# A change to a kernel

A Trainium2 kernel in raw Bass. Each change is traced through the code before it is run; then its result is given, and at the end why.

## The inputs

From the reference program:

~~~python
D_MODEL = 1024
BATCH = 1
SEQ = 128
DEPTH = 4
DEC_BATCH = 1
DEC_SEQ = 128
PAST_LEN = 128
GRID_W = 64
MIXER_KINDS = ('attn', 'mlstm', 'gla')
N_MIXERS = 3
EPS = 1e-6
ATT_HEADS = 16
ATT_KV_HEADS = 4
ATT_GROUP = ATT_HEADS // ATT_KV_HEADS
HEAD_DIM = D_MODEL // ATT_HEADS
WINDOW = 128
Q_BLOCK = 128
ROPE_BASE = 10000.0
MLSTM_HEADS = 8
MLSTM_DK = D_MODEL // MLSTM_HEADS
MLSTM_DV = 2 * D_MODEL // MLSTM_HEADS
MLSTM_CHUNK = 64
CONV_W = 3
GLA_HEADS = 4
GLA_DK = D_MODEL // 2 // GLA_HEADS
GLA_DV = D_MODEL // GLA_HEADS
GLA_GATE_RANK = 16
GLA_TAU = 16.0
GLA_CHUNK = 16
N_EXPERTS = 16
N_GROUPS = 4
EXPERTS_PER_GROUP = N_EXPERTS // N_GROUPS
TOP_K = 2
D_EXPERT = D_MODEL // 2
kernel_name = 'hybrid_dit_attn_mlstm_gla_moe_step'
~~~

The reference program's inputs, by name, type and shape:

~~~text
x_prompt: float32 [1, 128, 1024]
x_sample: float32 [1, 128, 1024]
cache_k_0: float32 [1, 128, 4, 64]
cache_v_0: float32 [1, 128, 4, 64]
state_mlstm_C_1: float32 [1, 2, 8, 256, 128]
state_mlstm_n_1: float32 [1, 2, 8, 128]
state_mlstm_m_1: float32 [1, 2, 8]
state_gla_S_2: float32 [1, 2, 4, 128, 256]
cache_k_3: float32 [1, 128, 4, 64]
cache_v_3: float32 [1, 128, 4, 64]
c: float32 [1, 1024]
c_ctx: float32 [1024]
w_mod: float32 [4, 1024, 6144]
b_mod: float32 [4, 6144]
norm1_g: float32 [4, 1024]
norm2_g: float32 [4, 1024]
final_g: float32 [1024]
router_w: float32 [1024, 16]
router_b: float32 [16]
moe_wg: float32 [4, 16, 1024, 512]
moe_wu: float32 [4, 16, 1024, 512]
moe_wd: float32 [4, 16, 512, 1024]
attn0_w_qkv: float32 [1024, 1536]
attn0_sink: float32 [16]
attn0_w_o: float32 [1024, 1024]
mlstm1_w_in: float32 [1024, 6176]
mlstm1_b_gates: float32 [32]
mlstm1_conv: float32 [3, 2048]
mlstm1_norm_g: float32 [2048]
mlstm1_w_out: float32 [2048, 1024]
gla2_w_in: float32 [1024, 3072]
gla2_w_a1: float32 [2, 1024, 16]
gla2_w_a2: float32 [2, 16, 512]
gla2_b_a: float32 [2, 512]
gla2_norm_g: float32 [1024]
gla2_w_out: float32 [1024, 1024]
attn3_w_qkv: float32 [1024, 1536]
attn3_sink: float32 [16]
attn3_w_o: float32 [1024, 1024]
~~~

## The kernel

This version passes the check below. Parts that the changes do not touch are left out, as marked.

~~~python
from contextlib import ExitStack
import numpy as np
import concourse.bass as bass
from concourse import mybir
F32 = mybir.dt.float32
I32 = mybir.dt.int32
ALU = mybir.AluOpType
ACT = mybir.ActivationFunctionType
AX = mybir.AxisListType
P = 128
D = 1024
T = 128
N2 = 2 * T
KD = D // P
# ... lines 15 to 19 left out
NE, NG, EPG = 16, 4, 4
FE = 512
SLOTS = 64
NPAIR = NE // 2
# ... lines 24 to 63 left out
    add("code_e", np.broadcast_to(np.tile(np.arange(16.0), 3), (P, 48)))
# ... lines 65 to 141 left out
STEP = {name: (sem, i + 1) for sem, names in STEPS.items() for i, name in enumerate(names)}
def program(nc, I, O):
    with ExitStack() as ctx:
        def sb(name, shape, dt=F32):
            return ctx.enter_context(nc.sbuf_tensor(name, shape, dt))
        sems = {}
        def S(name):
            name = STEP[name][0] if name in STEP else name
            if name not in sems:
                sems[name] = ctx.enter_context(nc.semaphore(name))
            return sems[name]
        PS = ctx.enter_context(nc.psum_tensor("PS", [P, 8, 512], F32))
# ... lines 154 to 157 left out
        HS = sb("HS", [P, 2, KD, N2])
        H, SQ = HS[:, 0], HS[:, 1]
# ... lines 160 to 162 left out
        RW = sb("RW", [P, KD, NE])
# ... lines 164 to 169 left out
        IDX = sb("IDX", [P, NPAIR], I32)
# ... lines 171 to 173 left out
        arena = sb("arena", [P, ARN])
# ... lines 175 to 188 left out
        def sm(at, *shape):
            return shaped(small[:, at:at + int(np.prod(shape))], shape)
        def c_(name):
            a, b = CONST[name]
            return CN[:, a:b]
        def prm(name, n, off=0):
            return PRM[:, PR[name] + off:PR[name] + off + n]
        def bank(b, lo=0, hi=512):
            return PS[:, b, lo:hi]
# ... lines 198 to 204 left out
        ident, ones = c_("ident"), c_("ones")
        BANKS = ((4, 5), (6, 7))
        XR = ar(0, 2, 1024)
        PT = ar(4096, 3, P)
        HT = ar(0, 2, 1024)
        OH = ar(4096, 2, NPAIR, 2, SLOTS)
# ... lines 211 to 214 left out
        WTS = ar(2048, 2, 320)
# ... lines 216 to 218 left out
        RT = ar(7680, 1920)
# ... lines 220 to 279 left out
        def serial(eng):
            count = {}
            def run(ins, sem):
                sem = STEP[sem][0] if sem in STEP else sem
                ins.then_inc(S(sem), 1)
                count[sem] = count.get(sem, 0) + 1
                eng.wait_ge(S(sem), count[sem])
            return run
        def wait(eng, sem, v):
            if not isinstance(v, int) or v > 0:
                eng.wait_ge(S(sem), v)
# ... lines 291 to 349 left out
        def _(sp):
            def load(n):
# ... lines 352 to 354 left out
                if BEHIND[n] is not None:
# ... lines 356 to 358 left out
            for l in range(DEPTH):
# ... lines 360 to 374 left out
                sp.wait_ge(S("ht"), 4 * (l + 1))
                load(n + SPARE - 1)
                for q in range(SPARE + RING, 3 * NE):
                    load(n + q)
                n += 3 * NE
                sp.wait_ge(S("gather"), 2 * NPAIR * (l + 1))
# ... lines 381 to 385 left out
                with sp.If(nx > 0):
                    for j in range(3):
                        wait(sp, *used(n - RING - SPARE + j))
                    with sp.Fori(0, nx) as i:
                        e = sp.value_load(EXI[0:1, bass.ds(i, 1)], min_val=0, max_val=NE - 1)
                        sp.wait_ge(S("x_down"), before + i)
                        for j, w in enumerate(("wg", "wu", "wd")):
                            sp.dma_start(slot_view(w, SLOT[n - RING - SPARE + j]), expert_weights(w, l, e, "(k p)" if w == "wd" else "(p k)")).then_inc(S(f"x_landed{j}"), 16)
                sp.wait_ge(S("x_down"), before + nx)
            sp.wait_ge(S("down"), 2 * NPAIR * DEPTH)
            sp.dma_start(FG, I["final_g"].partition_broadcast(P)).then_inc(S("load_b"), 16)
            for s, y in enumerate(("y_prompt", "y_sample")):
# ... lines 398 to 403 left out
        def _(pool):
# ... lines 405 to 415 left out
            pool.dma_start(RW[:], I["router_w"].rearrange("(k p) n -> p k n", p=P)).then_inc(S("load_g"), 16)
            def rows(l):
                pool.wait_ge(S("idx"), l + 1)
                pool.wait_ge(S("rows"), 32 * (l + 1))
                for p in range(1, NPAIR):
                    pool.wait_ge(S("gather"), 2 * NPAIR * l + 2 * max(p - 1, 1))
                    pool.indirect_dma_start(HT[:, p % 2], None, HR, bass.IndirectOffsetOnAxis(IDX[:, p:p + 1], 0),
                                            bounds_check=N2 - 1, oob_is_err=False).then_inc(S(f"slot_rows{p % 2}"), 16)
            rows(0)
# ... lines 425 to 430 left out
            rows(1)
# ... lines 432 to 435 left out
            rows(2)
            rows(3)
        @block.scalar
        def _(act):
            run = serial(act)
            A = nc.scalar.activation
            def load(dst, src, sem):
                act.dma_start(dst, src).then_inc(S(sem), 16)
# ... lines 444 to 459 left out
            for a, l in enumerate((0, 3)):
# ... lines 461 to 467 left out
                act.wait_ge(S("mod_rows"), ORDER.index(MODS[g][-1]) + 1)
                run(A(MP[g], bank(7), ACT.Copy), "mod_sb")
            eps1 = c_("eps")[0:1]
            def norm(n):
                run(A(sm(636, 1)[0:1], eps1, ACT.Sqrt), "scalar")
                for k in range(KD):
                    act.wait_ge(S("x"), KD * (n + 1) - KD + k + 1)
                    run(A(SQ[:, k], X[:, k], ACT.Square), "sq")
                act.wait_ge(S("sumsq"), n + 1)
# ... lines 477 to 482 stand in the diff
            def attention(a, l):
                load(CK[:, :, 0], I[f"cache_k_{l}"][0], "load_ck")
                load(CK[:, :, 1], I[f"cache_k_{l}"][0], "load_ck")
                load(VX[:, 1, :, 0:HD], I[f"cache_v_{l}"][0], "load_ck")
                for m in range(2):
                    act.wait_ge(S("a_k"), 2 * a + m + 1)
                    run(A(KR[:, m], bank(m, 0, N2), ACT.Copy), "a_k_sb")
                act.wait_ge(S("a_kv"), 2 * a + 1)
# ... lines 491 to 496 left out
                run(A(sm(636, 1)[0:1], eps1, ACT.Exp), "scalar")
# ... lines 498 to 519 left out
                kd = PS[:, 0:2].rearrange("p b (j n) -> p (b j) n", j=2)
# ... lines 521 to 534 left out
            def mlstm():
# ... lines 536 to 569 left out
                for q in range(4):
# ... lines 571 to 574 left out
                    for j in range(4):
                        c = 8 * d + 4 * hg + j
                        for s in range(2):
                            rows = bank(4 + 2 * (q % 2) + j // 2, N2 * (j % 2) + T * s, N2 * (j % 2) + T * s + T)
                            run(A(mW[:, s, d, 4 * hg + j], rows, ACT.Exp, bias=mCOL[:, s, c:c + 1]), "l_w")
                    for m in range(4 * q, 4 * q + 4):
                        act.wait_ge(S("l_o"), m + 1)
                        run(A(mO[:, m], bank(m % 2, 0, N2), ACT.Sigmoid), "l_o_sb")
# ... lines 583 to 595 left out
                def first(h):
# ... lines 597 to 608 left out
                def root(half):
                    run(A(mRT[:, :, 4 * half:4 * half + 4], mSS[:, :, 4 * half:4 * half + 4], ACT.Sqrt, bias=c_("eps"), scale=1.0 / MDV), "l_root")
# ... lines 611 to 617 left out
                first(0)
                lead(1, (1,))
                first(1)
                first(2)
                second(0)
                first(3)
                run(A(sm(636, 1)[0:1], eps1, ACT.Sqrt), "scalar")
# ... lines 625 to 627 left out
                first(4)
                second(2)
                first(5)
                second(3)
                root(0)
                first(6)
                scaled(0)
                second(4)
                first(7)
# ... lines 637 to 645 left out
                run(A(mJ[0:8], PS[0:8, 4, 0:N2], ACT.Copy), "l_n_sb")
# ... lines 647 to 649 left out
            def gla():
                after(act, "g_u")
                run(A(gU, PS[0:64, 4, 0:N2], ACT.Copy), "g_u_sb")
# ... lines 653 to 690 left out
                run(A(sm(636, 1)[0:1], eps1, ACT.Sqrt), "scalar")
# ... lines 692 to 695 left out
                def root(half):
                    run(A(gRT[:, :, 2 * half:2 * half + 2], gSS[:, :, 2 * half:2 * half + 2], ACT.Sqrt, bias=c_("eps"), scale=1.0 / GDV), f"g_root{half}")
# ... lines 698 to 700 left out
                        run(A(gZ[:, s, 2 * half], bank(2 * half, GDV * s, GDV * s + GDV), ACT.Copy, scale=gRN[:, s, 2 * half:2 * half + 1]), "g_za")
                squares(0)
                squares(1)
                root(0)
                squares(2)
                scaled(0)
                squares(3)
                root(1)
                scaled(1)
# ... lines 710 to 717 stand in the diff
                    rows = HT[:, b // 2].rearrange("t (k p) -> t p k", k=KD)[:, 64 * (b % 2):64 * (b % 2) + 64]
                    run(A(rows, bank(b).rearrange("t (p k) -> t p k", k=KD), ACT.Copy), "ht_sb")
                    if b % 2:
                        load(HR[P * (b // 2):P * (b // 2) + P], HT[:, b // 2], "rows")
                def evac(dst, src, func, sem, value):
                    A(dst, src, func).then_inc(S(sem), 1)
                    act.wait_ge(S(sem), value)
                def wts(n, par, b):
                    act.wait_ge(S("turn_w"), n + 1)
                    evac(WTS[:, par, 0:N2], bank(b, 0, N2), ACT.Copy, "wts", n + 1)
                def pair(n, par, more=True, first=False):
# ... lines 729 to 735 stand in the diff
                    for j in range(2):
                        act.wait_ge(S("down"), 2 * n + j + 1)
                        evac(YS[:, 512 * j:512 * j + 512], bank(here[j]), ACT.Copy, "ys", 2 * n + j + 1)
                n0 = NPAIR * l
                wts(n0, 0, 2)
                pair(n0, 0, first=True)
                pair(n0 + 1, 1)
                with act.Fori(1, NPAIR // 2 - 1) as i:
# ... lines 744 to 767 left out
            run(A(sm(636, 1)[0:1], eps1, ACT.Sqrt), "scalar")
            for j, (s, c) in enumerate(((0, 0), (1, 0), (0, 1), (1, 1))):
# ... lines 770 to 772 left out
            run(A(YR, YSS[:, :, 0], ACT.Sqrt, bias=c_("eps"), scale=1.0 / D), "y_root")
        @block.tensor
        def _(pe):
            mm, tp = pe.matmul, pe.transpose
            def group(out, pairs, sem=None, first=True, final=True):
                pairs = list(pairs)
                for i, (a, b) in enumerate(pairs):
                    ins = mm(out, a, b, start=first and i == 0, stop=final and i == len(pairs) - 1)
                if sem:
                    ins.then_inc(S(sem), 1)
# ... lines 783 to 790 left out
            for j in range(3):
                ins = tp(bank(4, P * j, P * j + P), PT[:, j], ident)
            ins.then_inc(S("prmT"), 1)
            pe.wait_ge(S("load_x"), 32)
            for b in range(4):
                for k in (2 * b, 2 * b + 1):
                    for s in range(2):
                        ins = tp(bank(b, N2 * (k % 2) + T * s, N2 * (k % 2) + T * s + T), XR[:, s, P * k:P * k + P], ident)
                ins.then_inc(S("xT"), 1)
            after(pe, "cs")
            def mod_rows(g, i):
                l, c = MODS[g][i]
                w = landed(pe, POS["mod", l, c])
                for k in range(KD):
                    r = 32 * (k % 4)
                    ins = mm(PS[r:r + 32, 7, :], CS[:, k, 30 - 2 * i:62 - 2 * i], w[:, k], start=(i == 0 and k < 4), stop=(i == len(MODS[g]) - 1 and k >= 4))
# ... lines 807 to 810 left out
            def mod_cols(g):
                n = 2 * len(MODS[g])
                pe.wait_ge(S("mod_sb"), g + 1)
                for j in range(4):
                    ins = mm(bank(7, n * j, n * j + n), MP[g][:, P * j:P * j + P], c_("fold")[:, 0:n], start=True, stop=True)
# ... lines 816 to 823 left out
            def warm(n):
                for _ in range(n):
                    mm(bank(6, 0, N2), ident, c_("slot1"), start=True, stop=True)
# ... lines 827 to 829 left out
            def attention(a, l):
                w = landed(pe, POS["qkv", l, 2])
                for m in range(2):
                    for k in range(KD):
                        if m == 0:
                            h_ready(2 * l, k)
                        ins = mm(bank(m, 0, N2), w[:, k, P * m:P * m + P], H[:, k], start=(k == 0), stop=(k == KD - 1))
                    ins.then_inc(S("a_k"), 1)
                group(bank(2), [(H[:, k, 0:T], w[:, k]) for k in range(KD)], "a_kv")
                group(bank(3, 0, 256), [(H[:, k, T:N2], w[:, k, 256:512]) for k in range(KD)], "a_kv")
                if l == 0:
                    mod_run(1, 0, 4)
                def query(m, half):
# ... lines 843 to 845 left out
                    for k in range(4 * half, 4 * half + 4):
                        ins = mm(bank(5 + m % 2, 0, N2), w[:, k, P * (m % 4):P * (m % 4) + P], H[:, k], start=(k == 0), stop=(k == KD - 1))
                    if half:
                        ins.then_inc(S("a_q"), 1)
                def rotate(m):
                    pe.wait_ge(S("a_q_sb"), 8 * a + m + 1)
                    mm(bank(5 + m % 2, N2, N2 + T), c_("rot"), QT[:, m, T:N2], start=True, stop=True).then_inc(S("a_q"), 1)
# ... lines 853 to 860 left out
                def turn_probs(m):
                    pe.wait_ge(S("a_exp"), 5 * (8 * a + m + 1))
                    for j in range(2):
                        for part in range(3):
                            ins = tp(bank(2 * (m % 2) + j, T * part, T * part + T), PBUF[:, j, T * part:T * part + T], ident)
# ... lines 866 to 937 left out
            def out_proj(sem, base, n0, src, r, begun=0):
                for c in range(2):
                    w = landed(pe, n0 + c)
                    for m in range(4 * c, 4 * c + 4):
# ... lines 942 to 944 left out
                        group(bank(m % 4, 0, N2), list(zip(tile(w, m % 4), [src[:, k] for k in range(KD)]))[k0:], sem, first=(k0 == 0))
            def mlstm():
# ... lines 947 to 971 left out
                def columns():
                    rows = [mRM[0:40, 0, 0:T], mRM[0:40, 0, T:N2], mEM[0:40, 0:T], mEM[0:40, T:N2], mSC[0:40, T:N2], mROW[0:40, 2, 0:T]]
# ... lines 974 to 1077 left out
                for c in range(2):
                    for r in range(2):
                        w = landed(pe, POS["mout", 1, (c, r)])
                        for m in range(4):
# ... lines 1082 to 1099 left out
                            if c == 1 and r == 1 and m == 0:
                                pe.wait_ge(S("l_c_sb"), 5)
                                for h in range(MH):
                                    ins = mm(PS[0:8, 4, 0:N2], c_("win")[:, 40 - h:48 - h], mKW[:, h].rearrange("p a b -> p (a b)"), start=(h == 0), stop=(h == MH - 1))
                                ins.then_inc(S("l_n"), 1)
            def gla():
                pe.wait_ge(S("load_a"), 32)
                for k in range(KD):
                    h_ready(4, k)
                    ins = mm(PS[0:64, 4, 0:N2], WA1[:, k], H[:, k], start=(k == 0), stop=(k == KD - 1))
                ins.then_inc(S("g_u"), 1)
                def qk(c):
                    w = landed(pe, POS["gin", 2, c])
                    for m in range(4):
                        wait(pe, "g_qk_sb", 4 * c + m - 3)
                        group(bank(m, 0, N2), zip(tile(w, m), [H[:, k] for k in range(KD)]), "g_qk")
# ... lines 1116 to 1129 left out
                for i in range(4):
# ... lines 1131 to 1134 left out
                    group(bank(i), [(H[:, k, T * s:T * s + T], w[:, k]) for k in range(KD)], "g_v")
# ... lines 1136 to 1138 left out
                def turn_keys(u):
                    after(pe, "g_sm")
                    wait(pe, "g_kt_sb", u)
                    for j in range(4):
                        ins = tp(bank(6, P * j, P * j + P), gSD[:, 4 * u + j], ident)
# ... lines 1144 to 1150 left out
                for i in range(2 * NB):
# ... lines 1152 to 1154 left out
                    group(bank(4 + i % 2, 0, N2), zip(tile(w, i % 4), [H[:, k] for k in range(KD)]), "g_r")
# ... lines 1156 to 1161 left out
                    for hs in range(8):
                        ins = mm(PS[GB * blk:GB * blk + GB, 2 * d + hs // 4, T * (hs % 4):T * (hs % 4) + T],
# ... lines 1164 to 1175 left out
                def turn_scores(c):
                    after(pe, f"g_am{c + 1}")
                    for j in range(4):
                        ins = tp(bank(4 + c, T * j, T * j + T), gT0[:, 4 * c + j], ident)
# ... lines 1180 to 1188 left out
                def turn_back(half):
                    pe.wait_ge(S("g_za"), 2 * half + 2)
                    pe.wait_ge(S("g_zv"), 2 * half + 2)
                    for h in (2 * half, 2 * half + 1):
                        for j in range(2):
                            for s in range(2):
                                ins = tp(bank(4 + h, N2 * j + T * s, N2 * j + T * s + T), gZ[:, s, h, P * j:P * j + P], ident)
# ... lines 1196 to 1212 left out
                for r in range(2):
                    pe.wait_ge(S("g_on"), 4 * r + 4)
                    for m in ((2, 3, 0, 1), (0, 1, 2, 3))[r]:
                        if r == 0 and m == 0:
                            pe.wait_ge(S("g_s_sb"), 4)
                        ins = group(bank(m, 0, N2), [(w[:, k, P * m:P * m + P], gOG[:, k]) for k in range(4 * r, 4 * r + 4)], None, first=(r == 0), final=(r == 1))
                        if r:
                            ins.then_inc(S("g_y"), 1)
                w = landed(pe, POS["gout", 2, 1])
                for m in range(4):
                    pe.wait_ge(S("x"), KD * 5 + m + 1)
                    group(bank(m, 0, N2), zip(tile(w, m), [gOG[:, k] for k in range(KD)]), "g_y")
            def moe(l):
                n0 = POS["wg", l, 0]
                n = 2 * l + 1
                if l == 0:
# ... lines 1229 to 1244 stand in the diff
                mm(bank(5, NE, 2 * NE), ones, M[:, 0], start=False, stop=True)
                mm(PS[0:1, 5, 32:48], ones[:, 0:1], M[:, 0], start=True, stop=False)
                mm(PS[0:1, 5, 32:48], ones[:, 0:1], M[:, 1], start=False, stop=True).then_inc(S("rank"), 1)
                pe.wait_ge(S("ht_sb"), 4 * (l + 1))
                def pick(out, rows, onehot, first, final):
                    return mm(out, rows, onehot, start=first, stop=final, skip_group_check=True)
                def gather(banks, sem):
                    for k in range(KD):
                        for s in range(2):
                            ins = pick(bank(banks[k // 4], P * (k % 4), P * (k % 4) + P), HT[:, s, P * k:P * k + P],
                                       PB[:, s].rearrange("p e t -> p (e t)"), s == 0, s == 1)
                        if k in (3, 7):
                            ins.then_inc(S(sem), 1)
                def turn_x(banks, par, sem):
                    for k in range(KD):
                        ins = tp(bank(banks[k // 4], P * (k % 4), P * (k % 4) + P), HT[:, par, P * k:P * k + P], ident)
# ... lines 1261 to 1277 stand in the diff
                            ins = mm(PS[64 * e:64 * e + 64, b, :], XG[:, k, 64 * e:64 * e + 64], w[:, k], start=(k == 0), stop=(k == KD - 1))
                    ins.then_inc(S(sem), 1)
                def turn_h(b, sem):
                    for f in range(4):
                        ins = tp(bank(b, P * f, P * f + P), HID[:, P * f:P * f + P], ident)
                    ins.then_inc(S(sem), 1)
                def down(ws, j, b):
                    for f in range(4):
                        for e, w in enumerate(ws):
                            ins = mm(PS[64 * e:64 * e + 64, b, :], HTS[:, f, 64 * e:64 * e + 64], w[:, f, 512 * j:512 * j + 512], start=(f == 0), stop=(f == 3))
                    return ins
                def scatter(par, sem=None, first=False, ts=range(8)):
                    for t in ts:
                        ins = pick(bank(t // 2, N2 * (t % 2), N2 * (t % 2) + N2), YS[:, P * t:P * t + P], WTS[:, par, 0:N2],
                                   first and t % 2 == 0, True)
                        if sem and t % 2:
                            ins.then_inc(S(sem), 1)
                def pair(n, par, i, first=False, more=True):
                    here, there = BANKS[par], BANKS[1 - par]
                    pe.wait_ge(S("xg"), 2 * n + 1)
                    def turned_rows():
                        pe.wait_ge(S(f"slot_rows{1 - par}"), 8 * i + (48 * l + 8 if par else 64 * l + 16))
# ... lines 1300 to 1306 stand in the diff
                            if i == 1:
                                pe.wait_ge(S("idx"), l + 1)
                            pe.wait_ge(S("ys"), 2 * n)
                            scatter(1 - par, first=(i == 1), ts=range(6))
                    if more and not first:
                        turned_rows()
                    pe.wait_ge(S("hid"), n + 1)
                    turn_h(here[0], "turn_h")
                    if not first:
                        scatter(1 - par, first=(i == 1), ts=range(6, 8))
                    if more:
                        pe.wait_ge(S("pw"), 4 * n + (4 * l + 12))
                        turn_w(here[1], "turn_w")
                    if more and first:
                        turned_rows()
                    pe.wait_ge(S("hts"), n + 1)
                    ws = [landed(pe, n0 + 6 * i + 4 + e) for e in range(2)]
                    down(ws, 0, here[0]).then_inc(S("down"), 1)
                    if more:
                        pe.wait_ge(S("wts"), n + 2)
                    down(ws, 1, here[1]).then_inc(S("down"), 1)
                q0 = NPAIR * l
# ... lines 1329 to 1333 left out
                pair(q0, 0, 0, first=True)
                for i in range(1, NPAIR):
                    pair(q0 + i, i % 2, i, more=(i + 1 < NPAIR))
# ... lines 1337 to 1341 left out
                with pe.If(nx > 0):
                    with pe.Fori(0, nx) as i:
# ... lines 1344 to 1351 left out
                        for j, w in enumerate(("wg", "wu")):
                            pe.wait_ge(S(f"x_landed{j}"), 16 * before + 16 * i)
                            w = slot_view(w, SLOT[n0 + 39 + j])
                            for k in range(KD):
                                for y in range(2):
                                    ins = mm(PS[64 * y:64 * y + 64, 6 + j, 0:256], XG[:, k, 64 * y:64 * y + 64], w[:, k, 256 * y:256 * y + 256], start=(k == 0), stop=(k == KD - 1))
                            ins.then_inc(S("x_t"), 1)
                        pe.wait_ge(S("x_v"), x_step(before, i, "x_hid"))
                        for f in range(2):
                            ins = tp(bank(4, P * f, P * f + P), HID[:, P * f:P * f + P], ident)
# ... lines 1362 to 1365 left out
                        for f in range(4):
                            for c in range(2):
                                ins = mm(PS[64 * c:64 * c + 64, 5, :], HTS[:, f % 2, 64 * (f // 2):64 * (f // 2) + 64], wd[:, f, 512 * c:512 * c + 512], start=(f == 0), stop=(f == 3))
# ... lines 1369 to 1371 left out
                        for t in range(4):
                            for c in range(2):
                                ins = pick(bank(2 * c + t // 2, N2 * (t % 2), N2 * (t % 2) + N2), YS[64 * c:64 * c + 64, P * t:P * t + P], WTS[64 * c:64 * c + 64, 0, 0:N2], False, True)
# ... lines 1375 to 1390 left out
            for k in range(KD):
                pe.wait_ge(S("x"), KD * 2 * DEPTH + k + 1)
                for s in range(2):
                    ins = tp(bank(4 + 2 * s + k // 4, P * (k % 4), P * (k % 4) + P), X[:, k, T * s:T * s + T], ident)
# ... lines 1395 to 1397 left out
        def _(v):
            run = serial(v)
            tt, ts, stt = v.tensor_tensor, v.tensor_scalar, v.scalar_tensor_tensor
# ... lines 1401 to 1409 left out
            def mods(g):
                v.wait_ge(S("mod_cols"), g + 1)
                n = len(MODS[g])
                rows = bank(7, 0, 8 * n).rearrange("p (j c s) -> p c j s", j=4, s=2)
                for l, lo, hi, at, scales in mod_parts(g):
                    m = MC[:, l % 2].rearrange("p (c j s) -> p c j s", j=4, s=2)[:, lo:hi]
                    bias = prm("bm", 4 * (hi - lo), 48 * l + 4 * lo).rearrange("p (c j) -> p c j", j=4)
                    run(tt(m, rows[:, at:at + hi - lo], last(bias, 2), ALU.add), "mod")
# ... lines 1418 to 1420 left out
            def norm(n, l=None, vec=None):
# ... lines 1422 to 1424 left out
                def xn(k):
                    tt(H[:, k], X[:, k], RS[:, 1], ALU.mult).then_inc(S("xn"), 1)
# ... lines 1427 to 1431 left out
                for k in range(KD):
                    if n and k + 1 < KD:
                        xn(k + 1)
                    if l is not None:
                        v.wait_ge(S("xn"), KD * n + k + 1)
                        ts(H[:, k, T:N2], H[:, k, T:N2], mod_col(l, vec + 1, k, 1), mod_col(l, vec, k, 1), ALU.mult, ALU.add).then_inc(S("h1"), 1)
            def residual(sem, base, l, vec, src, each=1):
                for m in range(KD):
                    v.wait_ge(S(sem), base + m // each + 1)
# ... lines 1441 to 1496 left out
            def mlstm():
# ... lines 1498 to 1508 left out
                def both(dst, src, init, op1, ones_=ones):
                    for d in range(2):
                        for s in range(2):
                            rows = slice(32 * d, 32 * d + 8)
# ... lines 1513 to 1580 left out
                def scale(half):
                    v.wait_ge(S("l_root"), half + 1)
                    run(v.reciprocal(mRN[:, :, 4 * half:4 * half + 4], mRT[:, :, 4 * half:4 * half + 4]), "l_rn")
                    for h in range(4 * half, 4 * half + 4):
                        run(ts(mZ[1][:, h], mZ[1][:, h], mRN[:, 1, h:h + 1], None, ALU.mult), "l_zs1")
# ... lines 1586 to 1610 left out
            def gla():
                for d in range(2):
                    v.wait_ge(S("g_z"), d + 1)
                    for h in range(GH):
                        run(ts(gLA[:, d, 2 * h:2 * h + 2], bank(4 + (4 * d + h) // 2 % 3, N2 * (h % 2), N2 * (h % 2) + N2).rearrange("p (s t) -> p s t", s=2),
# ... lines 1616 to 1626 left out
                for d in range(2):
                    b32 = gB[:, d].rearrange("p a (i t) -> p (a i) t", t=GB)
                    run(tt(gQI[:, d].rearrange("p a (i t) -> p (a i) t", t=GB), b32, b32[:, :, GB // 2:GB // 2 + 1].broadcast_to([P, 8 * NB, GB]), ALU.subtract), "g_qd")
                def diff(i):
                    d, blk, lo, hi = gla_block(i)
                    ref = gB[:, d, :, GB * blk + GB // 2:GB * blk + GB // 2 + 1].broadcast_to([P, 8, hi - lo])
# ... lines 1633 to 1639 left out
                for i in range(2 * NB):
# ... lines 1641 to 1652 left out
                    if i == 0:
                        for e in range(2):
                            bcx = gB[:, e].rearrange("p (h s) t -> p h s t", s=2)[:, :, 0]
                            t = T - 1 if e == 0 else 0
                            run(tt(gSD[:, 4 * e:4 * e + 4], bcx[:, :, t:t + 1].broadcast_to([P, 4, T]), bcx, ALU.subtract), "g_sd")
# ... lines 1658 to 1661 left out
                    if i == 4:
                        for c in range(2):
                            run(tt(gAM[:, 4 * c:4 * c + 4], bank(c).rearrange("p (j t) -> p j t", j=4), mid(c_("ge"), 4), ALU.mult), "dve" if c == 0 else "g_am0")
# ... lines 1665 to 1669 left out
                for c in range(2):
                    g = gT0[:, 4 * c:4 * c + 4]
                    run(tt(g, bank(2 + c).rearrange("p (j t) -> p j t", j=4), mid(c_("le"), 4), ALU.mult), "dve")
# ... lines 1673 to 1677 left out
                def scaled(half):
# ... lines 1679 to 1681 left out
                    for s in range(2):
                        run(ts(gZ[:, s, h], bank(h, GDV * s, GDV * s + GDV), gRN[:, s, h:h + 1], None, ALU.mult), "g_zv")
# ... lines 1684 to 1689 left out
                scaled(1)
                gated(0)
                gated(1)
                residual("g_y", 0, 2, 2, lambda m: bank(m % 4, 0, N2))
            def moe(l):
                def two(at, n=NE):
                    return RT[:, at:at + 2 * n].rearrange("p (s e) -> p s e", s=2)
                def flat(at, n):
                    return RT[:, at:at + n]
# ... lines 1699 to 1704 stand in the diff
                    c = RT[:, at:at + 32 * src.shape[1]].rearrange("p (g i j) -> p g i j", g=src.shape[1], i=4)
                    rows, other = last(src, 4), src.unsqueeze(2).broadcast_to([P, src.shape[1], 4, 4])
                    first = c_("first").rearrange("p (i j) -> p i j", i=4).unsqueeze(1).broadcast_to([P, src.shape[1], 4, 4])
                    go(tt(c[:, :, :, 4:8], other, rows, ALU.is_equal))
                    go(tt(c[:, :, :, 0:4], other, rows, ALU.is_gt))
                    go(tt(c[:, :, :, 4:8], c[:, :, :, 4:8], first, ALU.mult))
                    return c
                g4 = RT[:, 288:320].rearrange("p (g e) -> p g e", e=EPG)
                n4, m4, v4 = [RT[:, at:at + 32].rearrange("p (g e) -> p g e", e=EPG) for at in (512, 544, 576)]
                go(v.tensor_reduce(n4, beaten(928, g4), AX.X, ALU.add))
                go(stt(v4, n4, 1.5, g4, ALU.is_lt, ALU.mult))
                go(ts(m4, n4, 1.5, None, ALU.is_lt))
                gs, ng = flat(608, 8).rearrange("p (s g) -> p s g", s=2), flat(616, 8).rearrange("p (s g) -> p s g", s=2)
                go(v.tensor_reduce(flat(608, 8), v4, AX.X, ALU.add))
                go(v.tensor_reduce(ng, beaten(1184, gs), AX.X, ALU.add))
                go(stt(RT[:, 384:416].rearrange("p (g e) -> p g e", e=EPG), last(flat(616, 8), EPG), 0.5, m4, ALU.is_lt, ALU.mult), "routed")
                go(tt(cmb, M, sc, ALU.mult))
                ws = flat(800, 2)
                go(v.tensor_reduce(ws, cmb, AX.X, ALU.add))
                go(v.reciprocal(ws, ws))
                go(tt(cmb, cmb, last(ws, NE), ALU.mult))
                v.wait_ge(S("rank"), l + 1)
                go(stt(rk, bank(5, 0, 2 * NE).rearrange("p (s e) -> p s e", s=2), 1.0, M, ALU.add, ALU.mult))
                cnt = RT[0:1, 804:820]
                go(v.tensor_copy(cnt, PS[0:1, 5, 32:48]))
                S1 = c_("slot1")
                def slots(e, s, y, lo, weighted):
                    r, c = [t[:, s, e:e + 1] if isinstance(e, int) else t[:, s, bass.ds(e, 1)] for t in (rk, cmb)]
                    if weighted:
                        return ts(WB[:, s, y], lo, r, c, ALU.is_equal, ALU.mult)
                    return ts(PB[:, s, y], lo, r, None, ALU.is_equal)
                def weights(p, n):
                    wait(v, "turn_w", n)
                    for j in range(4):
                        slots(p + NPAIR * (j // 2), j % 2, j // 2, S1[:, 0:SLOTS], True).then_inc(S("pw"), 1)
                    v.wait_ge(S("pw"), 4 * n + (4 * l + 8))
                def onehot(s):
                    e = rk[:, s].rearrange("t (y p) -> t p y", y=2)[:, 1:NPAIR]
                    at = S1[:, 0:SLOTS].unsqueeze(1).unsqueeze(1).broadcast_to([P, NPAIR - 1, 2, SLOTS])
                    go(tt(OH[:, s, 1:NPAIR], at, last(e, SLOTS), ALU.is_equal), "onehot")
                def copy(dst, src, sem, value):
                    v.tensor_copy(dst, src).then_inc(S(sem), 1)
                    v.wait_ge(S(sem), value)
# ... lines 1748 to 1755 left out
                def pair(n, par, more=True):
                    here, there = BANKS[par], BANKS[1 - par]
                    v.wait_ge(S("up"), 2 * n + 2)
                    v.wait_ge(S("silu"), n + 1)
                    tt(by_k(HID), row(SG), row(bank(here[1])), ALU.mult).then_inc(S("hid"), 1)
                    v.wait_ge(S("hid"), n + 1)
                    v.wait_ge(S("turn_h"), n + 1)
                    copy(HTS, bank(here[0]).rearrange("p (f t) -> p f t", f=4), "hts", n + 1)
                    if more:
                        xg(n + 1, there)
                n0 = NPAIR * l
                for j in range(4):
                    slots(NPAIR * (j // 2), j % 2, j // 2, S1[:, 0:SLOTS], False).then_inc(S("pw"), 1)
# ... lines 1769 to 1772 left out
                onehot(0)
                onehot(1)
                fl, cu = RT[0:1, 832:880], RT[0:1, 880:928]
                for b in range(3):
                    go(ts(RT[0:1, 832 + 16 * b:848 + 16 * b], cnt, 64.0 * (b + 1), None, ALU.is_gt), "dve")
                go(v.tensor_tensor_scan(cu, ones[0:1, 0:48], fl, 0.0, ALU.mult, ALU.add), "dve")
                go(tt(fl, fl, cu, ALU.mult), "dve")
                eq = RT[0:1, 1024:1408].rearrange("p (j i) -> p j i", j=8)
# ... lines 1781 to 1789 stand in the diff
                    go(v.memset(cum, 0.0), "dve")
# ... lines 1791 to 1800 stand in the diff
                weights(3, n0 + 3)
                with v.Fori(1, NPAIR // 2 - 1) as i:
                    pair(2 * i + n0, 0)
                    weights(2 * i + 2, 2 * i + (n0 + 2))
                    pair(2 * i + (n0 + 1), 1)
                    weights(2 * i + 3, 2 * i + (n0 + 3))
                pair(n0 + 6, 0)
                pair(n0 + 7, 1, False)
                nx = v.value_load(EXI[0:1, 16:17], min_val=0, max_val=8)
                before = v.value_load(EXI[0:1, 17:18], min_val=1, max_val=64)
                with v.If(nx > 0):
                    with v.Fori(0, nx) as i:
                        e = v.value_load(EXI[0:1, bass.ds(i, 1)], min_val=0, max_val=NE - 1)
# ... lines 1814 to 1816 left out
                        for j in range(4):
                            if j < 2:
                                ins = slots(e, j, 0, at, False)
                            else:
                                r, c = [t[:, j - 2, bass.ds(e, 1)] for t in (rk, cmb)]
                                ins = ts(WB[:, j - 2], mid(at, 2), r, c, ALU.is_equal, ALU.mult)
# ... lines 1823 to 1825 left out
                        for j, (sem, count) in enumerate((("x_v", x_step(before, i, "x_wts")), ("x_v", x_step(before, i, "x_half")))):
                            copy(XG[:, 4 * j:4 * j + 4].rearrange("p k (y t) -> p k y t", y=2), bank(4, 256 * j, 256 * j + 256).rearrange("p (k t) -> p k t", k=4).unsqueeze(2).broadcast_to([P, 4, 2, 64]), sem, count)
                        v.wait_ge(S("x_t"), x_step(before, i, "x_turn_w"))
                        copy(WTS[:, 0, 0:N2], bank(5, 0, N2), "x_v", x_step(before, i, "x_xg"))
# ... lines 1830 to 1866 left out
    I = {k[3:]: nc.dram_tensor(k, a.shape, F32, kind="ExternalInput").ap() for k, a in arrays.items()}
# ... lines 1868 to 1871 left out
~~~

## The check

Each version is built for the chip and then run in the instruction-level simulator with its race detector on. The run must end, and the outputs must be finite and agree with the reference within bounds. A version can fail by a data race, a semaphore race, a deadlock, NaN or inf, wrong values, a read of memory that it has not written, or a refusal by the build. The simulator fills memory that was never written with NaN and refuses most reads of bytes that still belong to an earlier tile. The race detector takes semaphore waits and drains, with what follows from them, as order. Queue order serves between TensorE's matmuls and transposes, except in the row-tile case below; on another engine it does not order a compute instruction's write after an earlier compute instruction's read, whatever the distance. It also counts as data races, when nothing orders them, two engines on one PSUM bank and 32-partition quadrant, reads included; two matmuls from different row tiles of one tiling mode into one bank and quadrant; and two Pool instructions in which different Q7 cores both read or both write the same 16 partitions, the cores being counted from each operand's start partition. A wait on an engine's compute instruction covers its earlier compute instructions. Most reads of SBUF or PSUM bytes last written under another tensor's name are refused, padding included.

## Change 1, to the kernel above

~~~diff
--- before.py
+++ after.py
@@ -477,6 +477,8 @@
                 run(A(RS[:, 0], bank(7 if n else 5, 0, N2), ACT.Sqrt, bias=c_("eps"), scale=1.0 / D), "root")
             def affine(n, l, v):
                 act.wait_ge(S("mod"), mod_done(l if v == 0 else l + 1))
+                if v:
+                    run(A(sm(636, 1)[0:1], eps1, ACT.Sigmoid), "scalar")
                 for k in range(KD):
                     act.wait_ge(S("xn"), KD * n + k + 1)
                     run(A(H[:, k, 0:T], H[:, k, 0:T], ACT.Identity, bias=mod_col(l, v, k, 0), scale=mod_col(l, v + 1, k, 0)), "h0")
@@ -710,8 +712,7 @@
                 state(2, 0)
                 state(3, 1)
             def moe(l):
-                run(A(RT[0:1, 480:481], eps1, ACT.Sigmoid), "scalar")
-                act.wait_ge(S("logit"), l + 1)
+                act.wait_ge(S("logit"), 2 * (l + 1))
                 run(A(RT[:, 256:288].rearrange("p (s e) -> p s e", s=2), PS[:, 4:6, 0:NE], ACT.Sigmoid), "score")
                 for b in range(4):
                     act.wait_ge(S("ht"), 4 * l + b + 1)
@@ -729,7 +730,7 @@
                     here = BANKS[par]
                     act.wait_ge(S("up"), 2 * n + 1)
                     if first:
-                        act.wait_ge(S("slot_id"), l + 1)
+                        act.wait_ge(S("slot_id"), 2 * l + 1)
                     evac(SG, bank(here[0]), ACT.Silu, "silu", n + 1)
                     if more:
                         wts(n + 1, 1 - par, here[1])
@@ -1229,16 +1230,21 @@
                     pe.wait_ge(S("load_g"), 16 * 11)
                 for k in range(KD):
                     h_ready(n, k)
-                    for s in range(2):
-                        ins = mm(bank(4 + s, 0, NE), H[:, k, T * s:T * s + T], RW[:, k], start=(k == 0), stop=(k == KD - 1))
+                    ins = mm(PS[0:NE, 5, N2:512], RW[:, k], H[:, k], start=(k == 0), stop=(k == KD - 1))
                 ins.then_inc(S("logit"), 1)
+                def rows(s, c):
+                    for k in range(4 * c, 4 * c + 4):
+                        ins = tp(bank(2 * s + c, P * (k % 4), P * (k % 4) + P), H[:, k, T * s:T * s + T], ident)
+                    ins.then_inc(S("ht"), 1)
+                rows(0, 0)
+                pe.wait_ge(S("routed"), 2 * l + 1)
                 for s in range(2):
-                    for c in range(2):
-                        for k in range(4 * c, 4 * c + 4):
-                            ins = tp(bank(2 * s + c, P * (k % 4), P * (k % 4) + P), H[:, k, T * s:T * s + T], ident)
-                        ins.then_inc(S("ht"), 1)
+                    ins = mm(bank(4 + s, 0, NE), RT[0:NE, T * s:T * s + T], ident[0:NE, 0:NE], start=True, stop=True)
+                ins.then_inc(S("logit"), 1)
+                for s, c in ((0, 1), (1, 0), (1, 1)):
+                    rows(s, c)
                 warm(WARM[2])
-                pe.wait_ge(S("routed"), l + 1)
+                pe.wait_ge(S("routed"), 2 * (l + 1))
                 M = RT[:, 384:416].rearrange("p (s e) -> p s e", s=2)
                 mm(bank(5, 0, NE), c_("lt"), M[:, 0], start=True, stop=True)
                 mm(bank(5, NE, 2 * NE), c_("lt"), M[:, 1], start=True, stop=False)
@@ -1261,17 +1267,26 @@
                         if k in (3, 7):
                             ins.then_inc(S(sem), 1)
                 def slot_id():
-                    pe.wait_ge(S("onehot"), 2 * (l + 1))
-                    for p in range(1, NPAIR):
+                    pe.wait_ge(S("onehot"), 3 * l + 2)
+                    for h in range(2):
                         for s in range(2):
-                            ins = mm(bank(3, p, p + 1), OH[:, s, p].rearrange("t y n -> t (y n)"), c_("tid")[:, s:s + 1], start=(s == 0), stop=(s == 1))
+                            for g in range(4):
+                                number = c_("tid")[:, s:s + 1].broadcast_to([P, 32])
+                                ins = mm(PS[32 * g:32 * g + 32, 3, P * h:P * h + P], number, OH[:, s, min(1 + 2 * g + h, NPAIR - 1)].rearrange("t y n -> t (y n)"), start=(s == 0), stop=(s == 1))
+                    ins.then_inc(S("slot_id"), 1)
+                def turn_id():
+                    pe.wait_ge(S("onehot"), 3 * l + 3)
+                    for h in range(2):
+                        ins = mm(bank(3, N2 + 4 * h, N2 + 4 * h + 4), WTS[:, 1, P * h:P * h + P], ident[:, 0:P:32], start=True, stop=True)
                     ins.then_inc(S("slot_id"), 1)
                 def turn_w(b, sem):
                     for s in range(2):
                         ins = tp(bank(b, T * s, T * s + T), WB[:, s].rearrange("p e t -> p (e t)"), ident)
                     ins.then_inc(S(sem), 1)
-                def up(ws, b, sem, ready=None):
+                def up(ws, b, sem, ready=None, between=None):
                     for k in range(KD):
+                        if between is not None and k == 1:
+                            between()
                         if ready is not None and k == KD // 2:
                             pe.wait_ge(S("xg"), ready)
                         for e, w in enumerate(ws):
@@ -1300,7 +1315,7 @@
                         turn_x(there, 1 - par, "gather")
                     for g in range(2):
                         ws = [landed(pe, n0 + 6 * i + 2 * g + e) for e in range(2)]
-                        up(ws, here[g], "up", 2 * n + 2 if g == 0 else None)
+                        up(ws, here[g], "up", 2 * n + 2 if g == 0 else None, turn_id if first and g else None)
                         if first and g == 0:
                             slot_id()
                         if not first and g == 0:
@@ -1699,6 +1714,8 @@
                 def go(ins, sem="dve"):
                     run(ins, sem)
                 sc, sel, M, cmb, rk = two(256), two(288), two(384), two(416), two(448)
+                v.wait_ge(S("logit"), 2 * l + 1)
+                go(v.tensor_copy(RT[0:NE, 0:N2], PS[0:NE, 5, N2:512]), "routed")
                 v.wait_ge(S("score"), l + 1)
                 go(tt(sel, sc, mid(RB[:, :], 2), ALU.add))
                 def beaten(at, src):
@@ -1781,9 +1798,17 @@
                 ec = RT[0:1, 1408:1792].rearrange("p (j i) -> p j i", j=8)
                 go(tt(eq, mid(fl, 8), last(c_("j1")[0:1], 48), ALU.is_equal), "dve")
                 fx = RT[0:1, 1792:1816]
-                for j, code in enumerate(("code_e", "code_b")):
+                def codes(j, code):
                     go(tt(ec, eq, mid(c_(code)[0:1], 8), ALU.mult), "dve")
                     go(v.tensor_reduce(fx[:, 8 * j:8 * j + 8], ec, AX.X, ALU.add), "dve")
+                codes(0, "code_e")
+                v.wait_ge(S("slot_id"), 2 * l + 1)
+                go(v.tensor_copy(WTS[:, 1, 0:N2], bank(3, 0, N2)), "onehot")
+                v.wait_ge(S("slot_id"), 2 * l + 2)
+                idf = RT[:, 480:488]
+                go(ts(idf.rearrange("p (g h) -> p h g", h=2), bank(3, N2, N2 + 8).rearrange("p (h g) -> p h g", h=2), 300.0, None, ALU.add))
+                go(v.tensor_copy(IDX[:, 1:NPAIR], idf[:, 0:NPAIR - 1]), "idx")
+                codes(1, "code_b")
                 go(v.tensor_copy(fx[:, 16:17], cu[:, 47:48]), "dve")
                 cum = sm(632, 8)[0:1, 0:1]
                 if l == 0:
@@ -1791,10 +1816,6 @@
                 go(ts(fx[:, 17:18], cum, 1.0, None, ALU.add), "dve")
                 go(tt(cum, cum, cu[:, 47:48], ALU.add), "dve")
                 go(v.tensor_copy(EXI[0:1, 0:18], fx[:, 0:18]), "table")
-                v.wait_ge(S("slot_id"), l + 1)
-                idf = RT[:, 480:480 + NPAIR - 1]
-                go(ts(idf, bank(3, 1, NPAIR), 300.0, None, ALU.add))
-                go(v.tensor_copy(IDX[:, 1:NPAIR], idf), "idx")
                 pair(n0, 0)
                 weights(2, n0 + 2)
                 pair(n0 + 1, 1)
~~~

### Trace

1. Hunks in order.
- `affine`: when `v` is nonzero, a dummy Sigmoid into `sm(636,1)`, semaphore `scalar`.
- ACT `moe`: the dummy Sigmoid into `RT[0:1,480]` goes; the score wait becomes `logit` 2(l+1).
- ACT `pair`: `slot_id` becomes 2l+1.
- PE router: logits go transposed into bank 5, columns 256..511, partitions 0..15; `RT[0:16,0:256]` is turned back into banks 4 and 5; `ht` groups are interleaved; `routed` becomes 2l+1 and 2l+2.
- PE `slot_id`: 16 matmuls into bank 3, columns 0..255; new `turn_id` into bank 3, columns 256..263; `up` gains `between`.
- DVE: a copy out of bank 5; codes split; `WTS[:,1]` becomes a staging buffer; `idf` widens to 8; `idx` moves ahead of `table`.

2. Dummy Sigmoid. `eps1` is defined above `norm`, so it is visible in `affine`. The target is scratch that other dummies on the same engine write, each through `run`, which waits for completion. `count` is kept at trace time, so moving the instruction keeps its own waits consistent. The removed write at RT column 480 leaves no reader short: `idf` is fully written by `ts` before its copy.

3. Transposed logits. `mm(PS[0:NE, 5, N2:512], RW[:, k], H[:, k], ...)`: stationary [128,16], moving [128,256], output [16,256], ending at column 512, exactly within one bank. Do both halves of `H[:, k]` exist? The removed lines read both halves behind the same `h_ready(n, k)`, so the wait has to cover the same bytes. Norm n=2l+1 is never 0, so `RS` comes from bank 7, not bank 5.

4. DVE copy. `v.wait_ge(S("logit"), 2 * l + 1)`, then RT[0:16,0:256] takes bank 5. For l=0 the values are logit 1, routed 1; for l=3 logit 7, routed 7. Meanwhile PE runs `rows(0,0)` into bank 0, so there is no bank conflict. Could PE write bank 5 early? It next does so after `routed` 2l+1, which the copy itself increments. Are older readers of RT columns 0..255 finished? The copy sits behind the current H, which sits behind the mixer's residual; the previous layer's PE reads come before those. Most of the arena views at lines 211 to 279 are left out, but any sharing view would have to be live across this point, or have an access not ordered against the copy, to matter, and nothing printed suggests one.

5. Turning back. `mm(bank(4 + s, 0, NE), RT[0:NE, T*s:T*s+T], ident[0:NE, 0:NE])` gives out[t,e] = RT[e,t], K=16, M=128: token-major logits as before. The K=16 matmul uses a smaller row tile than the K=128 logit matmul into bank 5. Is that pair ordered other than by queue? Yes: the logit matmul is covered by DVE's wait and DVE's `routed` by PE's wait. The later K=128 rank matmuls follow `routed` 2(l+1), behind ACT's score read and DVE's chain. The second `start` clears bits in bank 5 only, whose logits have been consumed.

6. Score and `ht`. ACT waits for logit 2l+2 and reads banks 4 and 5 while PE fills 1, 2, 3 and warms 6. The `ht` groups still arrive in order (0,0), (0,1), (1,0), (1,1), which are banks 0,1,2,3, matching `4 * l + b + 1`. Is there a cycle? PE waits for DVE's copy, which needs only logit 2l+1 and DVE's own norm, which PE's `h_ready` had required already. The cycle suspicion fails.

7. `routed` counts. DVE increments once at the copy, once at `"routed"` on the mask: 2l+1, 2l+2. PE's mask wait 2(l+1) is the second. All increments come from one engine, each waited for by `run`, so no wait can be met by a different increment.

8. Slot ids. `onehot` now rises three times a layer: 3l+1 and 3l+2 for `onehot(0)` and `onehot(1)`, 3l+3 for the staging copy. PE waits for 3l+2: l=0 gives 2, l=3 gives 11. Matmuls: stationary [128,32] of repeated `tid`, moving OH [128,128], output partitions 32g..32g+31, columns 128h. Column starts 0/32/64/96 are legal, and `mod_rows` writes 32-row outputs at 32*(k%4) likewise. For h=0, g=0..3 give p=1,3,5,7; for h=1, p=2,4,6 and min(8,7)=7. OH index 0, never written, is not read.

9. Accumulation. Within one h, all four quadrants start with s=0, then s=1 adds. The Trainium skill's PSUM page states that a starting matmul clears bits over the bank and the quadrants written, so the interleaved groups in separate quadrants are independent. For h=1 the start clears bits of quadrant g, but h=0 is complete there and its data stays. All row tiles are full height. The result is 32 equal rows per quadrant over 256 columns, all 128 partitions written.

10. Staging. DVE waits for `slot_id` 2l+1 and copies bank 3 columns 0..255 into `WTS[:, 1, 0:N2]`. PE next touches bank 3 in `turn_id`, behind `onehot` 3l+3. In between it runs only k=0 of `up` into bank 5, so no collision follows. Who else owns WTS[1]? The previous layer's last scatter read it, ahead of that layer's residual on DVE. This layer's first ACT write is `wts(n0 + 1, 1, here[1])`, after `turn_w` n0+2. PE issues that after `turn_id`, so ACT's write is behind both the DVE write and the PE read.

11. `turn_id`. Stationary WTS[:,1,128h..] [128,128], moving `ident[:, 0:P:32]` [128,4]: out[m,g] = WTS[32g,128h+m], the slot m id of pair 1+2g+h. Unselected rows are finite copies, so 0 times them is harmless. The second start clears bits, not the first four columns' data. It runs between k=0 and k=1 of bank 5's groups, but writes bank 3, so those groups keep their bits. `turn_id if first and g` makes it one call per layer. slot_id: 2l+1, 2l+2.

12. `idf`. Output view h,g at index 2g+h takes column 256+4h+g: index 0 is pair 1, 1 is pair 2, 6 is pair 7, 7 the duplicate. IDX[:,1:8] takes 0..6. Width 480..487 ends below `n4` at 512 and begins after `rk` ends at 480. The values still add 300, as before.

13. Does ACT's weaker wait expose OH? Silu waits for 2l+1, after every OH read; `turn_id` reads only WTS. DVE's own later writes follow `idx`. This one closes on `PS[32 * g..., OH[...]` all preceding the first increment.

14. `idx` before `table`. Could a waiter on `idx` have leaned on EXI? Pool's `rows` uses IDX only. PE at i==1 uses it to free bank 3, and DVE's last bank 3 read precedes `idx`. Readers of EXI on SP come after all gathers, on PE after all pairs; those depend on `hid`, which DVE increments after `table`. `ec` is reused by `codes(1)` after its first reduce has been waited for; `eq` is untouched in between.

15. Deadlock around `turn_id`. DVE before the staging copy needs xg(n0) and early work (lines 1769 to 1772 left out), all of which preceded the `slot_id` wait before too. PE's first `slot_id` is behind `up` g=0, needing only xg and landed weights. ACT needs 2l+1 only. No loop appears.

16. Legality. A step-0 stationary operand and a step-32 moving operand are element steps along the partition, which the encoding carries; the Trainium skill names no bar on repeats here. DVE reads PSUM with one input and writes fp32.

17. Weighing: no fault was found in the printed lines. The riskiest new access is the staging in `WTS[:,1]`, closed by `act.wait_ge(S("turn_w"), n + 1)`, behind `turn_id` in PE order. Residual doubt lies in the repeated stationary operand and hidden arena views. The forecast is a pass.

Verdict before the run: it passes the check (chance of passing: 84 in 100).

### Result

The version passed the check.

## Why change 1 passed

A near version failed with a data race:

~~~text
RaceCondition: Single-core race (core 0)
READ(arena) without proper synchronization with prior op WRITE(arena) which is DVE instruction #180, but this READ is only synchronized with DVE instructions through #179.
Prior Instruction I-10138 : DVE TensorScalarPtr wait:S[dve]>=81 out=[dt.float32@arena_set+8064:[[17800, 128], [1, 32]]] in=[dt.float32@arena_set+8296:[[17800, 128], [1, 8], [0, 4]], 0.5, dt.float32@arena_set+8224:[[17800, 128], [1, 32]]] op0=AluOpType.is_lt reverse0=False op1=AluOpType.mult reverse1=False apply_transpose=False is_tensor_scalar_addr=False is_scalar_tensor_tensor=True is_tensor_tensor_scan=False negate_second_output=False  update:S[routed]++1
[cut]
~~~

From that version to this one:

~~~diff
--- before.py
+++ after.py
@@ -478,4 +478,6 @@
             def affine(n, l, v):
                 act.wait_ge(S("mod"), mod_done(l if v == 0 else l + 1))
+                if v:
+                    run(A(sm(636, 1)[0:1], eps1, ACT.Sigmoid), "scalar")
                 for k in range(KD):
                     act.wait_ge(S("xn"), KD * n + k + 1)
@@ -711,5 +713,4 @@
                 state(3, 1)
             def moe(l):
-                run(A(RT[0:1, 480:481], eps1, ACT.Sigmoid), "scalar")
                 act.wait_ge(S("logit"), 2 * (l + 1))
                 run(A(RT[:, 256:288].rearrange("p (s e) -> p s e", s=2), PS[:, 4:6, 0:NE], ACT.Sigmoid), "score")
@@ -1715,5 +1716,5 @@
                 sc, sel, M, cmb, rk = two(256), two(288), two(384), two(416), two(448)
                 v.wait_ge(S("logit"), 2 * l + 1)
-                v.tensor_copy(RT[0:NE, 0:N2], PS[0:NE, 5, N2:512]).then_inc(S("routed"), 1)
+                go(v.tensor_copy(RT[0:NE, 0:N2], PS[0:NE, 5, N2:512]), "routed")
                 v.wait_ge(S("score"), l + 1)
                 go(tt(sel, sc, mid(RB[:, :], 2), ALU.add))
~~~

The easiest break was the second use of `routed`. `run` keeps a count per semaphore, `count[sem] = count.get(sem, 0) + 1`, and waits for that count. The added `go(v.tensor_copy(RT[0:NE, 0:N2], PS[0:NE, 5, N2:512]), "routed")` both increments and counts, so DVE's own waits are 2l+1 after the copy and 2l+2 after the mask.

The near version raised `routed` with a bare `.then_inc(S("routed"), 1)`. The count missed it, so in the first layer the mask's `run` waited for 1, a value the copy had already supplied. In layer l it waited for l+1, while that layer's copy had already brought the semaphore to 2l+1.

The message fits: the prior write ends in `update:S[routed]++1` at offset 8064 = 7680 + 384, which is `M`, and the reader is ordered only through #179, not #180. The reader is not named; likely it is `go(tt(cmb, M, sc, ALU.mult))`, since PE waits for `2 * (l + 1)`.

The rule is in the code (`serial`) and in the check, which wants a wait or an explicit drain between dependent DVE instructions. The Trainium skill's VectorE page agrees that the pipeline drain does not make a same-engine read after a write safe.

The trace in hindsight. The forecast was right. Step 7 decided it: two `routed` increments a layer, 2l+1 and 2l+2, "each waited for by `run`", which is what the near version lacked. Step 17 ranked the `WTS[:,1]` staging riskiest; the near fault lay in step 7's line instead. Steps 4 (older users of RT columns 0..255), 10 (the previous layer's last scatter), 14 (the EXI loads) and 15 (the DVE work before the `slot_id` wait) rested partly on left-out lines. The pass settles, for the build and the simulator, the doubts over the repeated stationary operand and the hidden arena views; on a chip both are not run.

To carry over. When a change adds another increment to a semaphore that a counting helper such as `run` waits on, check that it goes through that helper, or that engine's later self-waits fall short and can be met before the write they are meant to cover.
